# A change to a kernel

A Trainium2 kernel in Tile. Each change is traced through the code before it is run; then its result is given, and at the end why.

## The inputs

From the reference program:

~~~python
D_MODEL = 1024
BATCH = 1
SEQ = 2048
DEPTH = 1
EXPAND = 2
D_MIX = EXPAND * D_MODEL
D_FOURIER = D_MIX // 2
D_GLA = D_MIX - D_FOURIER
N_FOURIER_GROUPS = 4
FOURIER_GROUP = D_FOURIER // N_FOURIER_GROUPS
N_GLA_HEADS = 4
D_GLA_KEY = D_GLA // 2
GLA_HEAD_K = D_GLA_KEY // N_GLA_HEADS
GLA_HEAD_V = D_GLA // N_GLA_HEADS
GATE_RANK = 16
GATE_LOGIT_NORMALIZER = 16.0
CHUNK = 64
EPS = 1e-6
SPLIT_SIZES = (D_FOURIER, D_FOURIER, D_GLA_KEY, D_GLA_KEY, D_GLA, D_GLA, GATE_RANK, GATE_RANK)
D_IN_PROJ = D_FOURIER * 2 + D_GLA_KEY * 2 + D_GLA * 2 + GATE_RANK * 2
kernel_name = "hymba_fnet_bigla_adaln_encoder"
_drawn_inputs = setup_inputs
def setup_inputs(seed: int = 0) -> dict:
    key = jax.random.key(seed)
    ks = jax.random.split(key, 16)
    f32 = jnp.float32
    nrm = lambda k, shape, s: jax.random.normal(k, shape, f32) * s
    return {
        "x": nrm(ks[0], (BATCH, SEQ, D_MODEL), 1.0),
        "c": nrm(ks[1], (BATCH, D_MODEL), 1.0),
        "norm_g": 1.0 + nrm(ks[2], (DEPTH, D_MODEL), 0.02),
        "w_ada": nrm(ks[3], (DEPTH, D_MODEL, 3 * D_MODEL), D_MODEL ** -0.5),
        "b_ada": nrm(ks[4], (DEPTH, 3 * D_MODEL), 0.02),
        "w_in": nrm(ks[5], (DEPTH, D_MODEL, D_IN_PROJ), D_MODEL ** -0.5),
        "w_fmap": nrm(ks[6], (DEPTH, N_FOURIER_GROUPS, FOURIER_GROUP, FOURIER_GROUP), FOURIER_GROUP ** -0.5),
        "w_af": nrm(ks[7], (DEPTH, GATE_RANK, D_GLA_KEY), GATE_RANK ** -0.5),
        "b_af": nrm(ks[8], (DEPTH, D_GLA_KEY), 0.1),
        "w_ab": nrm(ks[9], (DEPTH, GATE_RANK, D_GLA_KEY), GATE_RANK ** -0.5),
        "b_ab": nrm(ks[10], (DEPTH, D_GLA_KEY), 0.1),
        "gla_norm_g": 1.0 + nrm(ks[11], (DEPTH, D_GLA), 0.02),
        "w_out": nrm(ks[12], (DEPTH, D_MIX, D_MODEL), D_MIX ** -0.5),
        "final_g": 1.0 + nrm(ks[13], (D_MODEL,), 0.02),
    }
def setup_inputs(seed=0):
    import zlib
    import numpy as np
    out = dict(_drawn_inputs(seed))
    spreads = {}
    factors = {'norm_g': 3.886, 'b_af': 4.513, 'b_ab': 3.995, 'gla_norm_g': 8.0, 'final_g': 2.733}
    for name, (base, spread) in spreads.items():
        noise = np.random.default_rng([zlib.crc32(name.encode()), seed]).standard_normal(out[name].shape)
        drawn = base * np.exp(spread * noise) if base else spread * noise
        out[name] = __import__('jax').numpy.asarray(drawn.astype(out[name].dtype))
    for name, factor in factors.items():
        out[name] = (out[name] * factor).astype(out[name].dtype)
    return out
~~~

## The kernel

This version passes the check below. Parts that the changes do not touch are left out, as marked.

~~~python
import math
from contextlib import ExitStack
import numpy as np
import concourse.bass as bass
import concourse.bacc as bacc
import concourse.tile as tile
from concourse import mybir
from concourse._compat import with_exitstack
from concourse.bass_utils import run_bass_kernel_spmd
F32 = mybir.dt.float32
F32R = mybir.dt.float32r
BF16 = mybir.dt.bfloat16
U8 = mybir.dt.uint8
AF = mybir.ActivationFunctionType
ALU = mybir.AluOpType
PSUM = bass.MemoryType.PSUM
DRAM = bass.MemoryType.DRAM
P = 128
L = 2048
D = 1024
KT = D // P
NG = 4
WC = 264
EPS = 1e-6
SLOT = {0: (8, None), 8: (9, None), 4: (10, 11), 2: (13, 15), 6: (12, 14),
        5: (1, 5), 3: (0, 4), 1: (3, 7), 7: (2, 6)}
PAIRS = [(0, 8), (1, 2), (3, 4), (5, 6), (7,)]
@with_exitstack
def hybrid_kernel(ctx, tc, i, out):
    nc = tc.nc
    V, S, G, T = nc.vector, nc.scalar, nc.gpsimd, nc.tensor
    def load(dst, src):
        nc.sync.dma_start(dst, src)
    def store(dst, src):
        nc.sync.dma_start(dst, src)
    def split(hi, lo, src):
        S.activation(hi, src, AF.Copy)
        V.tensor_tensor(lo, src, hi.bitcast(F32), ALU.subtract)
    def mm3(ps, terms):
        n = 3 * len(terms)
        k = 0
        for (ah, al, bh, bl) in terms:
            for a, b in ((ah, bh), (ah, bl), (al, bh)):
                T.matmul(ps, a, b, start=(k == 0), stop=(k == n - 1))
                k += 1
    dram = ctx.enter_context(tc.tile_pool(name="dram", bufs=1, space=DRAM))
    qd_ = dram.tile([P, 8, 4, 256], F32, name="q_d")
    kd_ = dram.tile([P, 8, 4, 256], F32, name="k_d")
    vd_ = dram.tile([16, P, 4 * WC], F32, name="v_d")
    rd_ = dram.tile([P, 16, 8, P], F32, name="r_d")
    yd_ = dram.tile([P, 16, 8, P], F32, name="yf_d")
    gd_ = dram.tile([P, L], F32, name="g_d")
    sd_ = dram.tile([16, 2, P, 256], F32, name="sb_d")
    fd_ = dram.tile([P, NG, 1024], F32, name="fold_d")
    gt_ = dram.tile([P, D], F32, name="gate_d")
    wd_ = dram.tile([16, P, D], F32, name="wo_d")
    od_ = dram.tile([16, 2, P, 512], F32, name="ob_d")
    cp = ctx.enter_context(tc.tile_pool(name="const", bufs=1))
    ident = cp.tile([P, P], F32, name="ident")
    ones = cp.tile([P, P], F32, name="ones")
    gs = cp.tile([P, KT], F32, name="gs")
    shift = cp.tile([P, KT], F32, name="shift")
    cact = cp.tile([P, KT], F32, name="cact")
    mhalf = cp.tile([P, 4], F32, name="mhalf")
    gcol = cp.tile([P, KT], F32, name="gcol")
    V.memset(ones[:], 1.0)
    V.memset(mhalf[:], -0.5)
    big = ctx.enter_context(tc.tile_pool(name="big", bufs=8))
    def big_tile(name):
        return big.tile([P, 4096], F32R, tag="big", name=name)
    def big_f32(name):
        return big.tile([P, 4096], F32, tag="big", name=name)
    ph1 = ExitStack()
    wp = ph1.enter_context(tc.tile_pool(name="w", bufs=3, side="right"))
    sp = ph1.enter_context(tc.tile_pool(name="stage", bufs=2, side="right"))
    pj = ph1.enter_context(tc.tile_pool(name="pj", bufs=3, space=PSUM, side="right"))
    fstack = ExitStack()
    up = fstack.enter_context(tc.tile_pool(name="u", bufs=1))
    pf = fstack.enter_context(tc.tile_pool(name="pf", bufs=1, space=PSUM))
    def pj_tile():
        return pj.tile([P, 512], F32, tag="pj", name="pj")
    def load_w_half(src, cols, h, pool=None):
        if pool is None:
            stg = sp.tile([P, 4, WC], F32, tag="wst", name="wst", bufs=1)
        else:
            stg = pool.tile([P, 4, 256], F32, tag="wst0", name="wst", bufs=2)
        load(stg[:, :, 0:cols], src[:, 4 * h:4 * h + 4, :])
        hi = wp.tile([P, 4, WC], F32R, tag="whi", name="whi")
        lo = wp.tile([P, 4, WC], F32R, tag="wlo", name="wlo")
        split(hi[:, :, 0:cols], lo[:, :, 0:cols], stg[:, :, 0:cols])
        return hi, lo
    def load_w(src, cols):
        return [load_w_half(src, cols, h) for h in range(2)]
    def stage_tile():
        return sp.tile([P, 512], F32, tag="st", name="st")
    def evac_q(blk, dst, scale, c, b, ps):
        s = stage_tile()
        S.activation(s[:], ps, AF.Copy, scale=scale)
        store(dst[:, 2 * b:2 * b + 2, 2 * (blk % 2) + c, :], s[:].rearrange("p (a t) -> p a t", a=2))
    hT = []
    with ExitStack() as st_stack:
        st = st_stack.enter_context(tc.tile_pool(name="start", bufs=2))
        ccol = st.tile([P, KT], F32, name="ccol", bufs=1)
        bcol = st.tile([P, KT, 2], F32, name="bcol", bufs=1)
        ng = st.tile([P, KT], F32, name="ng", bufs=1)
# ... lines 106 to 109 left out
        load(gcol[:], i["gla_g"])
        S.activation(cact[:], ccol[:], AF.Silu)
        def new_h(b):
            hT.append(tuple(big_tile(f"hT_{n}{b}")[:].rearrange("p (k t) -> p k t", k=KT) for n in ("hi", "lo")))
            return hT[b]
        def modulate(hi, lo, x, k, n):
            g_, s_ = gs[:, k:k + 1], shift[:, k:k + 1]
            if n != 512 and k in (1, 3, 5, 7):
                V.tensor_scalar(x, x, g_, s_, ALU.mult, ALU.add)
                V.tensor_copy(hi, x)
                V.tensor_tensor(lo, x, hi.bitcast(F32), ALU.subtract)
                return
            S.activation(hi, x, AF.Identity, bias=s_, scale=g_)
            if n == 512:
                rest = st.tile([P, 512], F32, tag="rest", name="rest")
                S.activation(rest[:], hi.bitcast(F32), AF.Identity, bias=s_, scale=-1.0)
                V.scalar_tensor_tensor(lo, x, g_, rest[:], ALU.mult, ALU.add)
            else:
                V.tensor_scalar(x, x, g_, s_, ALU.mult, ALU.add)
                V.tensor_tensor(lo, x, hi.bitcast(F32), ALU.subtract)
        def load_rows(tt):
            xr = st.tile([P, D], F32, tag="xr", name="xr", bufs=2)
            load(xr[:], i["x"][tt * P:(tt + 1) * P, :])
            return xr
        def rms(xr, pin=False):
            ms = st.tile([P, 2], F32, tag="ms", name="ms", bufs=4)
            sq = S.activation(xr[:], xr[:], AF.Square, accum_out=ms[:, 0:1])
            if pin:
                tc.keep_in_program_order(sq)
            G.tensor_scalar(ms[:, 1:2], ms[:, 0:1], 1.0 / D, EPS, ALU.mult, ALU.add)
            rs = st.tile([P, 1], F32, tag="rs", name="rs", bufs=4)
            G.tensor_tensor(rs[:], ms[:, 1:2], mhalf[:, 0:1], ALU.pow)
            return rs
        def load_x(hb):
            b, o = hb // 2, (hb % 2) * 256
            xb = st.tile([P, KT, 256], F32, tag="xb", name="xb", bufs=2)
            load(xb[:], i["xT"][b][:, :, o:o + 256])
            return xb
        def bcast_rstd(pair):
            rb = pf.tile([P, 256], F32, tag="pq", name="rb", bufs=2)
            for t in range(2):
                T.matmul(rb[:, t * P:(t + 1) * P], pair[t][:, 0:1].to_broadcast([P, P]), ident[:],
                         start=True, stop=True)
            return rb
        xt = up.tile([P, KT, 512], F32, tag="U", name="xt")
        ada = [big_f32(f"ada{j}") for j in range(4)]
        fin = big_f32("fold_in")
        fout = big_f32("fold_out")
        tabs = fin[:, 0:1024].rearrange("p (k w) -> p k w", k=2)
        wf = fin[:, 1024:3072].rearrange("p (g k d) -> p g k d", g=NG, k=2)
        def ada_block(j):
            return ada[j // 2][:, (j % 2) * 2048:(j % 2 + 1) * 2048].rearrange("p (k w) -> p k w", k=KT)
        wst0 = []
        def load_wst(h):
            stg = st.tile([P, 4, 256], F32, tag="wst0", name="wst", bufs=2)
            load(stg[:], i["w_in"][0][:, 4 * h:4 * h + 4, :])
            wst0.append(stg)
        for n in range(2):
            load(xt[:, 4 * n:4 * n + 4], i["xT"][0][:, 4 * n:4 * n + 4])
        load(tabs, i["chtab"].rearrange("k p w -> p k w"))
        load(wf[:, 0:2], i["w_fmap"][0:2].rearrange("g (k p) d -> p g k d", p=P))
        load(wf[:, 2:4], i["w_fmap"][2:4].rearrange("g (k p) d -> p g k d", p=P))
        load(ada_block(0), i["w_ada"][0])
        load_wst(0)
        load(ada_block(1), i["w_ada"][1])
        load(ada_block(2), i["w_ada"][2])
        load(ada_block(3), i["w_ada"][3])
        load_wst(1)
        load(ada_block(4), i["w_ada"][4])
        load(ada_block(5), i["w_ada"][5])
        load(ada_block(6), i["w_ada"][6])
        load(ada_block(7), i["w_ada"][7])
        rows = [load_rows(4), load_rows(5)]
        xb = load_x(2)
        def split_wst(h):
            hi = wp.tile([P, 4, WC], F32R, tag="whi", name="whi")
            lo = wp.tile([P, 4, WC], F32R, tag="wlo", name="wlo")
            S.activation(hi[:, :, 0:256], wst0[h][:], AF.Copy)
            KO(V.tensor_tensor(lo[:, :, 0:256], wst0[h][:], hi[:, :, 0:256].bitcast(F32), ALU.subtract))
            w_u0.append((hi, lo))
        p8 = st_stack.enter_context(tc.tile_pool(name="p8", bufs=1, space=PSUM))
        def fold(g):
            for w in range(2):
                ps = p8.tile([P, 2, 256], F32, tag="fold", name="fold")
                for ct in range(2):
                    for k in range(2):
                        T.matmul(ps[:, ct, :], tabs[:, k, w * 256 + ct * P:w * 256 + (ct + 1) * P], wf[:, g, k, :],
                                 start=(k == 0), stop=(k == 1))
                S.activation(fout[:, (2 * g + w) * 512:(2 * g + w + 1) * 512], ps[:].rearrange("p c d -> p (c d)"),
                             AF.Copy)
        KO = tc.keep_in_program_order
        w_u0 = []
        ssum = st.tile([P, 512], F32, tag="ssum", name="ssum", bufs=1)
        for k in range(KT):
# ... lines 204 to 206 left out
            sq = st.tile([P, 512], F32, tag="rest", name="sq")
            S.activation(sq[:], xt[:, k, :], AF.Square)
            KO(V.tensor_tensor(ssum[:], ssum[:], sq[:], ALU.add))
        b1 = st.tile([P, KT], F32, name="b1", bufs=1)
        KO(V.tensor_scalar(b1[:], bcol[:, :, 1], 1.0, None, ALU.add))
        fold(0)
        ss = pf.tile([P, 4], F32, tag="pq", name="ss", bufs=2)
        for t in range(4):
            T.matmul(ss[:, t:t + 1], ssum[:, t * P:(t + 1) * P], ones[:, 0:1], start=True, stop=True)
        ms0 = st.tile([P, 4], F32, name="ms0", bufs=1)
        rs0 = st.tile([P, 4], F32, name="rs0", bufs=1)
        rb0 = st.tile([P, 512], F32, name="rb0", bufs=1)
        accs = {}
        def accum(j):
            wa = ada_block(j)
            acc = accs[j] = st.tile([P, 256], F32, tag="acc", name="acc")
            if False:
                G.tensor_scalar(acc[:], wa[:, 0], cact[:, 0:1], None, ALU.mult)
                for k in range(1, KT):
                    G.tensor_scalar(wa[:, k], wa[:, k], cact[:, k:k + 1], None, ALU.mult)
                    G.tensor_tensor(acc[:], acc[:], wa[:, k], ALU.add)
                return
            KO(V.tensor_scalar(acc[:], wa[:, 0], cact[:, 0:1], None, ALU.mult))
            for k in range(1, KT):
                KO(V.scalar_tensor_tensor(acc[:], wa[:, k], cact[:, k:k + 1], acc[:], ALU.mult, ALU.add))
        hi0, lo0 = new_h(0)
        u_ps = [pj_tile() for _ in range(3)] + [pf.tile([P, 512], F32, tag="mp", name="quad", bufs=2)]
        V.tensor_scalar(ms0[:], ss[:], 1.0 / D, EPS, ALU.mult, ALU.add)
        G.tensor_tensor(rs0[:], ms0[:], mhalf[:], ALU.pow)
        rbp = pf.tile([P, 512], F32, tag="pq", name="rbp", bufs=2)
        for t in range(4):
            T.matmul(rbp[:, t * P:(t + 1) * P], rs0[:, t:t + 1].to_broadcast([P, P]), ident[:], start=True, stop=True)
        S.activation(rb0[:], rbp[:], AF.Copy)
        accum(0)
        split_wst(0)
        fold(1)
        for j in range(KT):
            wa = ada_block(j)
            cps = pf.tile([P, 2], F32, tag="pq", name="cps", bufs=2)
            for w in range(2):
                if j in (2, 4, 6):
                    for k in range(KT):
                        T.matmul(cps[:, w:w + 1], wa[:, k, w * P:(w + 1) * P], cact[:, k:k + 1],
                                 start=(k == 0), stop=(k == KT - 1))
                else:
# ... lines 252 to 254 left out
            KO(V.scalar_tensor_tensor(gs[:, j:j + 1], cps[:, 1:2], b1[:, j:j + 1], ng[:, j:j + 1], ALU.add, ALU.mult))
            g_, s_ = gs[:, j:j + 1], shift[:, j:j + 1]
            hi, lo = hi0[:, j, :], lo0[:, j, :]
            KO(S.activation(hi, xt[:, j, :], AF.Identity, bias=s_, scale=g_))
            rest = st.tile([P, 512], F32, tag="rest", name="rest")
            KO(S.activation(rest[:], hi.bitcast(F32), AF.Identity, bias=s_, scale=-1.0))
            for n in {0: (1,), 1: (3,), 3: (5,), 5: (7,)}.get(j, ()):
                accum(n)
            KO(V.scalar_tensor_tensor(lo, xt[:, j, :], g_, rest[:], ALU.mult, ALU.add))
            if j == 2:
                split_wst(1)
            if j == 5:
                pair = [rms(x, True) for x in rows]
            wh, wl = (x[:, j % 4, 0:256] for x in w_u0[j // 4])
            for t in range(4):
                ts_ = slice(t * P, (t + 1) * P)
                for n, (a, b) in enumerate(((hi[:, ts_], wh), (hi[:, ts_], wl), (lo[:, ts_], wh))):
                    T.matmul(u_ps[t][:, 0:256], a, b, start=(j == 0 and n == 0), stop=(j == KT - 1 and n == 2))
        for g in range(2, NG):
            fold(g)
        for hb in range(2, 8):
            b, o = hb // 2, (hb % 2) * 256
            if hb % 2 == 0:
                new_h(b)
            if hb == 5:
                store(fd_, fout[:].rearrange("p (g w) -> p g w", g=NG))
            if hb > 2:
                rows, xb = [load_rows(2 * hb), load_rows(2 * hb + 1)], load_x(hb)
                pair = [rms(x) for x in rows]
            rb = bcast_rstd(pair)
            if hb == 2:
                for k in range(KT):
                    V.tensor_tensor(xb[:, k], xb[:, k], rb[:], ALU.mult)
            else:
                rbs = st.tile([P, 1, 256], F32, tag="rbs", name="rbs")
                S.activation(rbs[:, 0], rb[:], AF.Copy)
                for n in range(2):
                    xh = xb[:, 4 * n:4 * n + 4]
                    G.tensor_tensor(xh, xh, rbs[:].to_broadcast([P, 4, 256]), ALU.mult)
            for k in range(KT):
                modulate(hT[b][0][:, k, o:o + 256], hT[b][1][:, k, o:o + 256], xb[:, k, :], k, 256)
    def proj_tok(src, cols, evac, w=None, first=0):
        w = w or load_w(src, cols)
        for tt in range(first, 16):
            b, o = tt // 4, (tt % 4) * P
            ps = pj_tile()
            mm3(ps[:, 0:cols],
                [(hT[b][0][:, k, o:o + P], hT[b][1][:, k, o:o + P],
                  w[k // 4][0][:, k % 4, 0:cols], w[k // 4][1][:, k % 4, 0:cols]) for k in range(KT)])
            evac(tt, ps[:, 0:cols])
    def proj_col(src, evac, first=0):
        w = load_w(src, 256)
        for b in range(first, 4):
            for c in range(2):
                ps = pj_tile()
                cs = slice(c * P, (c + 1) * P)
                mm3(ps[:],
                    [(w[k // 4][0][:, k % 4, cs], w[k // 4][1][:, k % 4, cs],
                      hT[b][0][:, k, :], hT[b][1][:, k, :]) for k in range(KT)])
                evac(c, b, ps[:])
    def do_q(blk, dst, scale, first=0):
        proj_col(i["w_in"][blk], lambda c, b, ps: evac_q(blk, dst, scale, c, b, ps), first)
    def do_r(blk):
        def evac(c, b, ps):
            s = stage_tile()
            V.tensor_copy(s[:], ps)
            store(rd_[:, 4 * b:4 * b + 4, 2 * (blk - 12) + c, :], s[:].rearrange("p (a t) -> p a t", a=4))
        proj_col(i["w_in"][blk], evac)
    def do_v(j):
        def evac(tt, ps):
            s = stage_tile()
            S.activation(s[:, 0:WC], ps, AF.Copy)
            store(vd_[tt, :, j * WC:(j + 1) * WC], s[:, 0:WC])
        proj_tok(i["w_v"][j], WC, evac)
    fp = None
    fconst = {}
    def stage1(U, h):
        hs = slice(h * P, (h + 1) * P)
        Tt = fp.tile([P, 8, P], F32, tag="T", name="T")
        r, t, c = math.sqrt(0.5), math.tan(math.pi / 8), math.cos(math.pi / 8)
        def X(a, b=None):
            return U[:, a:(a + 1 if b is None else b), hs]
        def W(a, b=None):
            return Tt[:, a:(a + 1 if b is None else b), :]
        def add(o, a, b):
            V.tensor_tensor(o, a, b, ALU.add)
        def sub(o, a, b):
            V.tensor_tensor(o, a, b, ALU.subtract)
        def fma(o, a, s, b):
            V.scalar_tensor_tensor(o, a, s, b, ALU.mult, ALU.add)
        def fms(o, a, s, b):
            V.scalar_tensor_tensor(o, a, s, b, ALU.mult, ALU.subtract)
        add(W(0, 8), X(0, 8), X(8, 16))
        sub(X(0, 8), X(0, 8), X(8, 16))
# ... lines 349 to 383 left out
    def fold_maps(g):
        stg = fp.tile([P, 2, 2, 256], F32, tag="T", name="wmst")
        load(stg[:].rearrange("p w c d -> p (w c d)"), fd_[:, g, :])
        wm = fp.tile([P, 2, 2, 2, 256], F32R, tag="wm", name="wm")
        for w in range(2):
            split(wm[:, 0, :, w, :], wm[:, 1, :, w, :], stg[:, w])
        return wm
    def gate_sums():
        acc = fp.tile([P, D], F32, tag="T", name="gacc")
        load(acc[:], i["b_gate"])
        for k in range(KT):
            wa = fp.tile([P, D], F32, tag=("gp", "PQ")[k % 2], name="gwa")
            load(wa[:], i["w_gate"][k * P:(k + 1) * P, :])
            V.scalar_tensor_tensor(acc[:], wa[:], cact[:, k:k + 1], acc[:], ALU.mult, ALU.add)
        return acc
    def gate_row(acc):
        g = fp.tile([P, D], F32, tag="gp", name="gate")
        for h in range(2):
            ps = pf.tile([P, 512], F32, tag="mp", name="gps", bufs=2)
            tc.keep_in_program_order(T.matmul(ps[:], ones[:], acc[:, h * 512:(h + 1) * 512], start=True, stop=True))
            S.activation(g[:, h * 512:(h + 1) * 512], ps[:], AF.Copy)
        store(gt_, g[:])
    def scale_out_weights(ks):
        g = fp.tile([P, D], F32, tag="gp", name="gater")
        load(g[:], gt_)
        for k in ks:
            w = fp.tile([P, 2, D], F32, tag="PQ", name="wos")
            load(w[:], i["w_out"][k * P:(k + 2) * P, :].rearrange("(a p) d -> p a d", p=P))
            for a in range(2):
                if k < 8:
                    G.tensor_tensor(w[:, a], w[:, a], g[:], ALU.mult)
                else:
                    V.scalar_tensor_tensor(w[:, a], w[:, a], gcol[:, k + a - 8:k + a - 7], g[:], ALU.mult, ALU.mult)
            store(wd_[k:k + 2].rearrange("a p d -> p a d"), w[:])
    def fourier(g, U, Z):
# ... lines 419 to 422 left out
        for pair in PAIRS:
            np_ = len(pair)
            PQ = fp.tile([P, 2, 2, 2, 2, P], F32R, tag="PQ", name="PQ")
            for j, l1 in enumerate(pair):
                a, bq = SLOT[l1]
                gp = fp.tile([P, 2, 2, 256], F32R, tag="gp", name="gp")
                if l1 == 0:
                    split(gp[:, 0, 0, :], gp[:, 1, 0, :], U[:, a, :])
                else:
                    tt = fp.tile([P, 2, 2, 256], F32, tag="T", name="tw")
                    c_, s_, n_ = (tw[:, l1 - 1, q:q + 1] for q in range(3))
                    if l1 == 8:
                        V.tensor_scalar(tt[:, 0, 0, :], U[:, a, :], c_, None, ALU.mult)
                        V.tensor_scalar(tt[:, 0, 1, :], U[:, a, :], s_, None, ALU.mult)
                    else:
                        V.tensor_scalar(tt[:, 1, 0, :], U[:, a, :], c_, None, ALU.mult)
                        V.tensor_scalar(tt[:, 1, 1, :], U[:, a, :], s_, None, ALU.mult)
                        V.scalar_tensor_tensor(tt[:, 0, 0, :], U[:, bq, :], n_, tt[:, 1, 0, :], ALU.mult, ALU.add)
                        V.scalar_tensor_tensor(tt[:, 0, 1, :], U[:, bq, :], c_, tt[:, 1, 1, :], ALU.mult, ALU.add)
                    split(gp[:, 0], gp[:, 1], tt[:, 0])
                pq = pf.tile([P, 2, 2, P], F32, tag="pq", name="pq", bufs=2)
                for ct in range(2):
                    cs = slice(ct * P, (ct + 1) * P)
                    terms = [(gp[:, 0, 0, cs], gp[:, 1, 0, cs], thi[:, 128:384], tlo[:, 128:384])]
                    if l1 != 0:
                        terms.append((gp[:, 0, 1, cs], gp[:, 1, 1, cs], thi[:, 0:256], tlo[:, 0:256]))
                    mm3(pq[:, ct].rearrange("p a t -> p (a t)"), terms)
                split(PQ[:, 0, :, :, j, :], PQ[:, 1, :, :, j, :], pq[:])
            def terms_of(w, q, dt):
                ds_ = slice(dt * P, (dt + 1) * P)
                res = []
                for ct in range(2):
                    if np_ == 2:
                        m = [PQ[:, hl, ct, q, :, :] for hl in range(2)]
                    else:
                        m = [PQ[:, hl, ct, :, 0, :] for hl in range(2)]
                    res.append((wm[:, 0, ct, w, ds_], wm[:, 1, ct, w, ds_], m[0], m[1]))
                return res
            for dt in range(2):
                zv = Z[:, dt, :].rearrange("p (l s) -> p s l", s=16)
                A = pf.tile([P, 2, 2, P], F32, tag="mp", name="mapA", bufs=2)
# ... lines 464 to 475 left out
                cm = fp.tile([P, 4, 2, P], F32, tag="T", name="cm")
                S.activation(cm[:, 0, 0:np_, :], bv, AF.Copy)
                V.tensor_tensor(cm[:, 1, 0:np_, :], av, cm[:, 0, 0:np_, :], ALU.add)
                V.tensor_tensor(cm[:, 2, 0:np_, :], av, cm[:, 0, 0:np_, :], ALU.subtract)
                V.tensor_tensor(z1, z1, cm[:, 1, 0:np_, :], ALU.mult)
                V.tensor_tensor(z2, z2, cm[:, 2, 0:np_, :], ALU.mult)
        for dt in range(2):
            store(yd_[:, :, 2 * g + dt, :], Z[:, dt, :].rearrange("p (s t) -> p s t", t=P))
    def do_u(g, w=None):
        U = up.tile([P, 16, 256], F32, tag="U", name="U")
        def evac(tt, ps):
            S.activation(U[:, tt, :], ps, AF.Copy)
        if g == 0:
            for t in range(4):
                evac(t, u_ps[t][:, 0:256])
        proj_tok(i["w_in"][g], 256, evac, w, 4 if g == 0 else 0)
        return U
    def do_z(g):
        Z = fp.tile([P, 2, L], F32, tag="Z", name="Z")
        def evac(c, b, ps):
            S.activation(Z[:, c, b * 512:(b + 1) * 512], ps, AF.Silu)
        proj_col(i["w_in"][4 + g], evac)
        return Z
    others = [[lambda: do_q(8, qd_, P ** -0.5), lambda: do_q(9, qd_, P ** -0.5)],
              [lambda: do_q(10, kd_, 1.0), lambda: do_q(11, kd_, 1.0)],
              [lambda: do_v(0), lambda: do_v(1)],
              [lambda: do_v(2), lambda: do_v(3)]]
    for g in range(NG):
        U = do_u(g, w_u0 if g == 0 else None)
        if fp is None:
            fp = fstack.enter_context(tc.tile_pool(name="f", bufs=1))
            thi = fp.tile([P, 384], F32R, name="thi")
            tlo = fp.tile([P, 384], F32R, name="tlo")
            tw = fp.tile([P, 8, 3], F32, name="tw")
            tt = fp.tile([P, 384], F32, tag="T", name="tabstg")
# ... lines 511 to 514 left out
        Z = do_z(g)
        fourier(g, U, Z)
        if g == 0:
            acc = gate_sums()
        if g in (1, 2):
            scale_out_weights(([4, 6, 8], [10, 12, 14])[g - 1])
        for f in others[g]:
            f()
        if g == 0:
            gate_row(acc)
            scale_out_weights([0, 2])
    fstack.close()
    gc = ctx.enter_context(tc.tile_pool(name="gconst", bufs=1))
    pg = ctx.enter_context(tc.tile_pool(name="pg", bufs=1, space=PSUM))
    gb = ph1.enter_context(tc.tile_pool(name="gback", bufs=1, side="right"))
    wab = [gc.tile([P, 512], F32R, name="wabf"), gb.tile([P, 512], F32R, name="wabb")]
    reset = gc.tile([P, 512], BF16, name="reset", bufs=1)
    mask = gc.tile([P, 256], U8, name="mask", bufs=1)
    V.memset(reset[:], 1.0)
    V.memset(reset[:].rearrange("p (c j) -> p c j", j=64)[:, :, 0:1], 0.0)
    with tc.tile_pool(name="ginit", bufs=1) as gi:
        sel = gi.tile([P, 2], F32, name="sel")
        load(sel[:], i["sel"])
        mf = gi.tile([P, 256], F32, name="mf")
        load(mf[:], i["mask"])
        V.tensor_copy(mask[:], mf[:])
        for h in range(2):
            cs = slice(h * 512, (h + 1) * 512)
            wst = gi.tile([P, 512], F32, name="wabs")
            load(wst[:], i["w_ab"][:, cs])
            hi = gi.tile([P, 512], F32R, name="wabhi")
            lo = gi.tile([P, 512], F32, name="wablo")
            split(hi[:], lo[:], wst[:])
            V.tensor_scalar(lo[:], lo[:], sel[:, 0:1], None, ALU.mult)
            V.scalar_tensor_tensor(wab[h][:], hi[:].bitcast(F32), sel[:, 1:2], lo[:], ALU.mult, ALU.add)
        for q in range(4):
            gl = gi.tile([P, 4, 32], F32, name="gl")
            load(gl[:], vd_[4 * q:4 * q + 4, :, D:D + 32].rearrange("s p c -> p s c"))
            g3 = gi.tile([P, 4, 3, 32], F32, name="g3")
            for j in range(3):
                V.tensor_copy(g3[:, :, j, :], gl[:])
            ps = pg.tile([P, 512], F32, tag="tr", name="gtr")
            for t in range(4):
                T.transpose(ps[0:96, t * P:(t + 1) * P], g3[:, t].rearrange("p a c -> p (a c)"), ident[:])
            gt = gi.tile([P, 512], F32, name="gt")
            S.activation(gt[0:96, :], ps[0:96, :], AF.Copy)
            V.tensor_copy(gt[96:128, :].rearrange("p (a t) -> p a t", a=4),
                          ones[96:128, :].rearrange("p (a t) -> p a t", a=1).to_broadcast([32, 4, P]))
            store(gd_[:, q * 512:(q + 1) * 512], gt[:])
    gp_ = ctx.enter_context(tc.tile_pool(name="gla", bufs=2))
    def gates(blk):
        gf = gp_.tile([P, 256], F32, name="gf", bufs=1)
        load(gf[:], gd_[:, blk * 256:(blk + 1) * 256])
        gt = gp_.tile([P, 256], F32R, tag="gt", name="gt")
        S.activation(gt[:], gf[:], AF.Copy)
        V.tensor_tensor(gt[32:64, :], gf[32:64, :], gt[32:64, :].bitcast(F32), ALU.subtract)
        return gt
    def pin_exp_ln(ins):
        with tc.issue_after(ins):
            S.preload_act_table_set("natural_log_exp_and_others")
    def prework(d, blk, hp, gt):
        qi = gp_.tile([P, 512], F32, tag="qi", name="qi")
        load(qi[:], qd_[:, blk, 2 * hp:2 * hp + 2, :].rearrange("p h t -> p (h t)"))
        ki = gp_.tile([P, 512], F32, tag="ki", name="ki")
        load(ki[:], kd_[:, blk, 2 * hp:2 * hp + 2, :].rearrange("p h t -> p (h t)"))
        lg = pg.tile([P, 512], F32, tag="lg", name="lg")
# ... lines 581 to 583 left out
        a = gp_.tile([P, 512], F32, tag="pa", name="pa", bufs=1)
        b = gp_.tile([P, 512], F32, tag="pb", name="pb", bufs=1)
        ab = S.activation(a[:], lg[:], AF.Abs)
        if d == 1 and blk == 7 and hp == 0:
            pin_exp_ln(ab.ins)
        S.activation(a[:], a[:], AF.Exp, scale=-1.0)
        S.activation(a[:], a[:], AF.Ln, bias=1.0)
        V.scalar_tensor_tensor(a[:], lg[:], 0.0, a[:], ALU.min, ALU.subtract)
        if d == 0:
            V.tensor_tensor_scan(b[:], reset[:], a[:], 0.0, ALU.mult, ALU.add)
# ... lines 594 to 598 left out
        sm = gp_.tile([P, 6, 8], F32, tag="sm", name="sm")
# ... lines 600 to 602 left out
        S.activation(eref, ref, AF.Exp, scale=1.0 / 16)
        V.tensor_tensor(b8, b8, sm[:, 0, :, None].to_broadcast([P, 8, 64]), ALU.subtract)
        S.activation(a[:], b[:], AF.Exp, scale=1.0 / 16)
        V.tensor_copy(ekl, a8[:, :, ls])
# ... lines 607 to 612 left out
        Q = gp_.tile([P, 4, 192], F32, tag="Q", name="Q")
        K = gp_.tile([P, 4, 192], F32, tag="K", name="K")
        def slots(X):
            return X[:].rearrange("p g (c j) -> p g c j", j=64)
        def four(x):
            return x[:].rearrange("p (g c j) -> p g c j", c=2, j=64)
        def bc(x):
            return x.rearrange("p (g c o) -> p g c o", c=2, o=1).to_broadcast([P, 4, 2, 64])
# ... lines 621 to 624 left out
        def eb(c):
            return e2[:, :, c:c + 1].to_broadcast([P, 4, 64])
# ... lines 627 to 629 left out
    def scores(d, pre, s):
        qi, ki, Q, K, _ = pre
        ps = pg.tile([P, 2, 192], F32, tag="sc", name="sc")
        kof, qof = (0, 128) if d == 0 else (64, 0)
        for h in range(2):
            g = 2 * h + s
            c0 = h * 256 + s * P
            T.matmul(ps[:, h, 0:128], ki[:, c0:c0 + P], qi[:, c0:c0 + P], start=True, stop=True)
            T.matmul(ps[:, h, 128:192], K[:, g, kof:kof + P], Q[:, g, qof:qof + 64], start=True, stop=True)
        return ps
    def update(d, pre, s, v, state, first):
        K, dec = pre[3], pre[4]
        kof = 64 if d == 0 else 0
        tp = pg.tile([P, 512], F32, tag="tr", name="ktr")
        kth = gp_.tile([P, 2, P], F32R, tag="kth", name="kth", bufs=1)
        ktl = gp_.tile([P, 2, P], F32R, tag="ktl", name="ktl", bufs=1)
# ... lines 646 to 648 left out
        up_ = pg.tile([P, 2, 256], F32, tag="big", name="upd", bufs=2)
        for h in range(2):
            hs = slice(h * 256, (h + 1) * 256)
            mm3(up_[:, h, :], [(kth[:, h, :], ktl[:, h, :], v[0][:, hs], v[1][:, hs])])
        for h in range(2):
# ... lines 654 to 659 left out
    def load_v(sc, hp):
        v = gp_.tile([P, 512], F32, tag="v", name="v", bufs=2)
        load(v[:], vd_[sc, :, hp * 512:(hp + 1) * 512])
        vh = gp_.tile([P, 512], F32R, tag="vh", name="vh")
        vl = gp_.tile([P, 512], F32R, tag="vl", name="vl")
        S.activation(vh[:], v[:], AF.Copy)
        G.tensor_tensor(vl[:], v[:], vh[:].bitcast(F32), ALU.subtract)
        return vh, vl
    def states():
        return [gp_.tile([P, 2, 256], F32, tag=f"state{h}", name=f"state{h}", bufs=1) for h in range(2)]
    st_b = states()
    gt_next = gates(7)
    for blk in range(7, -1, -1):
# ... lines 673 to 675 left out
        for hp in range(2):
            pre = prework(1, blk, hp, gt)
            for s in (1, 0):
# ... lines 679 to 681 left out
                sb = gp_.tile([P, 2, P], F32, tag="S", name="sb")
                S.activation(sb[:], ps[:, :, 0:128], AF.Copy)
                V.tensor_copy(sb[64:128, :, 0:64], ps[64:128, :, 128:192])
                store(sd_[sc, hp], sb[:].rearrange("p h t -> p (h t)"))
                if sc != 15:
                    ob = pg.tile([P, 2, 256], F32, tag="big", name="ob", bufs=2)
# ... lines 688 to 690 left out
                    obs = gp_.tile([P, 512], F32, tag="o", name="obs")
                    S.activation(obs[:], ob[:].rearrange("p h t -> p (h t)"), AF.Copy)
                    store(od_[sc, hp], obs[:])
                if sc != 0:
# ... lines 695 to 697 left out
    def core_fwd(sc, pre, st_f):
        s = sc % 2
        os_ = []
        for hp in range(2):
            v = load_v(sc, hp)
            sb = gp_.tile([P, 2, P], F32, tag="S", name="sf")
# ... lines 704 to 707 left out
            sh = gp_.tile([P, 2, P], F32R, tag="sh", name="sh", bufs=1)
            sl = gp_.tile([P, 2, P], F32R, tag="sl", name="sl", bufs=1)
            split(sh[:], sl[:], sb[:])
            on = pg.tile([P, 2, 256], F32, tag="big", name="on", bufs=2)
            for h in range(2):
                hs = slice(h * 256, (h + 1) * 256)
                for k, (a_, b_) in enumerate(((sh, v[0]), (sh, v[1]), (sl, v[0]))):
                    T.matmul(on[:, h, :], a_[:, h, :], b_[:, hs], start=(k == 0), stop=(sc == 0 and k == 2))
                if sc != 0:
                    T.matmul(on[:, h, :], pre[hp][2][:, 2 * h + s, 0:128], st_f[hp][:, h, :],
                             start=False, stop=True)
            o = gp_.tile([P, 512], F32, tag="o", name="o")
            onf = on[:].rearrange("p h t -> p (h t)")
# ... lines 721 to 724 left out
            else:
                V.tensor_copy(o[:], onf)
            os_.append(o)
        return os_
    st_f = states()
# ... lines 730 to 734 left out
    def split_out_weights(j, stages):
        hi, lo = big_tile(f"wo_hi{j}"), big_tile(f"wo_lo{j}")
        wo.append((hi, lo))
        for m in range(4):
            w = stages[m % len(stages)]()
            load(w, wd_[4 * j + m])
            cs = slice(m * D, (m + 1) * D)
            S.activation(hi[:, cs], w, AF.Copy)
            (G if m in (1, 3) else V).tensor_tensor(lo[:, cs], w, hi[:, cs].bitcast(F32), ALU.subtract)
    def st_io():
        return op.tile([P, D], F32, tag="io", name="wot", bufs=1)[:]
    def st_w(tag):
        pool = sp if tag == "wst" else wp
        def make():
            t = pool.tile([P, 4 * WC], F32, tag=tag, name="wot", **({"bufs": 1} if tag == "wst" else {}))
            return t[:, 0:D]
        return make
# ... lines 752 to 754 left out
    op = ctx.enter_context(tc.tile_pool(name="out", bufs=2, side="right"))
    po = ctx.enter_context(tc.tile_pool(name="po", bufs=3, space=PSUM, side="right"))
    def st_io2():
        return op.tile([P, D], F32, tag="io2", name="wot", bufs=1)[:]
    def rstd(ss, n, width):
        r = op.tile([P, 4], F32, tag="rstd", name="rstd", bufs=4)
        G.tensor_scalar(r[:, 0:n], ss, 1.0 / width, EPS, ALU.mult, ALU.add)
        G.tensor_tensor(r[:, 0:n], r[:, 0:n], mhalf[:, 0:n], ALU.pow)
        return r
    def load_sr(sc):
        sr = op.tile([P, 8, P], F32, tag="sr", name="sr", bufs=1)
        load(sr[:], rd_[:, sc])
        pin_exp_ln(S.activation(sr[:], sr[:], AF.Silu).ins)
        return sr
    def tail_fwd(sc, os_, sr):
        halves = []
        for hp in range(2):
            o = os_[hp]
            ss = op.tile([P, 2], F32, tag="ss", name="ss", bufs=4)
            for h in range(2):
                jk = op.tile([P, 256], BF16, tag="jk", name="jk", bufs=1)
                S.activation(jk[:], o[:, h * 256:(h + 1) * 256], AF.Square, accum_out=ss[:, h:h + 1])
            r = rstd(ss[:], 2, 256)
            for h in range(2):
                V.tensor_scalar(o[:, h * 256:(h + 1) * 256], o[:, h * 256:(h + 1) * 256], r[:, h:h + 1], None,
                                ALU.mult)
            tp = pg.tile([P, 4, P], F32, tag="tr", name="otr")
# ... lines 782 to 785 left out
            hi = op.tile([P, 4, P], F32R, tag="ghi", name="ghi", bufs=3)
            lo = op.tile([P, 4, P], F32R, tag="glo", name="glo", bufs=3)
            split(hi[:], lo[:], y)
            halves.append((hi, lo))
        return halves
    def load_yf(sc):
        yf = []
        for hp in range(2):
            y = op.tile([P, 4, P], F32, tag="y", name="y", bufs=1)
            load(y[:], yd_[:, sc, 4 * hp:4 * hp + 4, :])
            hi = op.tile([P, 4, P], F32R, tag="fhi", name="fhi", bufs=3)
            lo = op.tile([P, 4, P], F32R, tag="flo", name="flo", bufs=2)
            split(hi[:], lo[:], y[:])
            yf.append((hi, lo))
        return yf
    def out_tile(sc, ygh, yf=None):
        ys = (yf or load_yf(sc)) + ygh
        x = op.tile([P, D], F32, tag="io", name="xr", bufs=1)
        load(x[:], i["x"][sc * P:(sc + 1) * P, :])
        ps = [po.tile([P, 512], F32, tag="po", name="po") for _ in range(2)]
        ss = op.tile([P, 2], F32, tag="ss", name="ss", bufs=4)
        def products(k, n, first, last):
            j, m = divmod(k, 4)
            yh, yl = (t[:, m, :] for t in ys[j])
            for a, lows in ((yh, (0, 1)), (yl, (0,))):
                for h in n:
                    cs = slice(m * D + h * 512, m * D + (h + 1) * 512)
                    for q in lows:
                        T.matmul(ps[h][:], a, wo[j][q][:, cs], start=(first and a is yh and q == 0),
                                 stop=(last and a is yl))
        def residual(n):
            xs = x[:, n * 512:(n + 1) * 512]
            V.tensor_tensor(xs, xs, ps[n][:], ALU.add)
            S.activation(ps[n][:], xs, AF.Square, accum_out=ss[:, n:n + 1])
        if sc == 15:
            for k in range(12):
                products(k, (0, 1), k == 0, False)
            for n in range(2):
                for k in range(12, 16):
                    products(k, (n,), False, k == 15)
                residual(n)
        else:
# ... lines 828 to 832 left out
        r = rstd(ss[:, 0:1], 1, D)
        for cs in ((slice(0, 512), slice(512, D)) if sc == 15 else (slice(0, D),)):
            V.scalar_tensor_tensor(x[:, cs], x[:, cs], r[:, 0:1], fg[:, cs], ALU.mult, ALU.mult)
            (S if cs.start else nc.sync).dma_start(out[sc * P:(sc + 1) * P, cs], x[:, cs])
    sr = load_sr(0)
    yf = load_yf(0)
    split_out_weights(3, [st_io2, st_io])
    fg = op.tile([P, D], F32, tag="io2", name="fg", bufs=1)
    load(fg[:], i["final_g"])
    pending = None
    for sc in range(16):
        if sc:
            os_ = core_fwd(sc, pre, st_f)
        if sc % 2 and sc != 15:
            gt = gates(sc // 2 + 1)
            pre = [prework(0, sc // 2 + 1, hp, gt) for hp in range(2)]
        if pending is not None:
            out_tile(*pending)
        yg = tail_fwd(sc, os_, sr if sc == 0 else load_sr(sc))
        pending = (sc, yg, yf if sc == 0 else None)
    out_tile(*pending)
def _tables():
# ... lines 855 to 865 left out
    t = np.arange(P)
    mask = ((t[:, None] // 64 == t[None, :] // 64) & (t[:, None] <= t[None, :])).astype(np.float32)
    sel = np.zeros((P, 2))
    lo_rows = (t >= 64) & (t < 96) | (t == 97)
    sel[lo_rows, 0] = 1
    sel[~lo_rows & (t < 97), 1] = 1
    f = lambda z: np.ascontiguousarray(z, dtype=np.float32)
    return {"seqtab": f(seq), "tw": f(tw), "chtab": f(ch), "mask": np.concatenate([mask, mask], axis=1),
            "sel": f(sel), "ident": np.eye(P, dtype=np.float32)}
def kernel(x, c, norm_g, w_ada, b_ada, w_in, w_fmap, w_af, b_af, w_ab, b_ab, gla_norm_g, w_out, final_g):
    A = lambda z: np.ascontiguousarray(np.asarray(z))
    x, c, norm_g, w_ada, b_ada, w_in, w_fmap = map(A, (x, c, norm_g, w_ada, b_ada, w_in, w_fmap))
    w_af, b_af, w_ab, b_ab, gla_norm_g, w_out, final_g = map(
        A, (w_af, b_af, w_ab, b_ab, gla_norm_g, w_out, final_g))
    f32 = x.dtype
    col = lambda z, n: A(z.reshape(n, P).T)
    ins = _tables()
    ins["x"] = A(x[0])
# ... lines 884 to 886 left out
    ins["gla_g"] = col(gla_norm_g[0], KT)
    ss = w_ada[0, :, 0:2 * D].reshape(KT, P, 2, KT, P)
    ins["w_ada"] = A(ss.transpose(3, 1, 0, 2, 4).reshape(KT, P, KT, 256))
    ins["w_gate"] = A(w_ada[0, :, 2 * D:])
    ins["b_col"] = A(b_ada[0, 0:2 * D].reshape(2, KT, P).transpose(2, 1, 0))
    bg = np.zeros((P, D), f32)
    bg[0] = b_ada[0, 2 * D:]
    ins["b_gate"] = bg
    win = w_in[0]
    nov = np.concatenate([win[:, 0:3072], win[:, 4096:5120]], axis=1)
    ins["w_in"] = A(nov.reshape(KT, P, 16, 256).transpose(2, 1, 0, 3))
    wv = np.concatenate([win[:, 3072:4096], win[:, 5120:5152]], axis=1)
    ins["w_v"] = A(wv.reshape(KT, P, 4, WC).transpose(2, 1, 0, 3))
# ... lines 900 to 908 left out
    ins["w_out"] = w_out[0]
    ins["final_g"] = A(np.broadcast_to(final_g[None, :], (P, D)))
    nc = bacc.Bacc("TRN2", target_bir_lowering=False, num_devices=1, dynamic_dma_scratch_size=1024)
    aps, arrays = {}, {}
    for n, a in ins.items():
        arrays[f"in_{n}"] = a
        aps[n] = nc.dram_tensor(f"in_{n}", a.shape, mybir.dt.from_np(a.dtype), kind="ExternalInput").ap()
    o = nc.dram_tensor("out_0_dram", (L, D), F32, kind="ExternalOutput").ap()
# ... lines 917 to 921 left out
~~~

## The check

Each version is built for the chip and then run in the instruction-level simulator with its race detector on. The run must end, and the outputs must be finite and agree with the reference within bounds. A version can fail by a data race, a semaphore race, a deadlock, NaN or inf, wrong values, a read of memory that it has not written, or a refusal by the build. The simulator fills memory that was never written with NaN and refuses most reads of bytes that still belong to an earlier tile. Tile gives a tile its slot at its first write; tiles of one tag take their slots in the order in which the code first writes them, while other ready work may be reordered; a deadlock over slots is found when the kernel is built.

## Change 1, to the kernel above

~~~diff
--- before.py
+++ after.py
@@ -152,9 +152,19 @@
                          start=True, stop=True)
             return rb
         xt = up.tile([P, KT, 512], F32, tag="U", name="xt")
-        ada = [big_f32(f"ada{j}") for j in range(4)]
+        ada = [big_f32(f"ada{j}") for j in range(3)]
         fin = big_f32("fold_in")
         fout = big_f32("fold_out")
+        wq = big_tile("wq")[:].rearrange("p (a k w) -> p a k w", a=2, k=KT)
+        wqst = []
+        def load_wq(h):
+            stg = st.tile([P, 4, 256], F32, tag="xr", name="wqst", bufs=2)
+            load(stg[:], i["w_in"][8][:, 4 * h:4 * h + 4, :])
+            wqst.append(stg)
+        def split_wq(h):
+            hi, lo = (wq[:, a, 4 * h:4 * h + 4] for a in range(2))
+            S.activation(hi, wqst[h][:], AF.Copy)
+            G.tensor_tensor(lo, wqst[h][:], hi.bitcast(F32), ALU.subtract)
         tabs = fin[:, 0:1024].rearrange("p (k w) -> p k w", k=2)
         wf = fin[:, 1024:3072].rearrange("p (g k d) -> p g k d", g=NG, k=2)
         def ada_block(j):
@@ -173,14 +183,13 @@
         load_wst(0)
         load(ada_block(1), i["w_ada"][1])
         load(ada_block(2), i["w_ada"][2])
+        load_wq(0)
         load(ada_block(3), i["w_ada"][3])
         load_wst(1)
         load(ada_block(4), i["w_ada"][4])
         load(ada_block(5), i["w_ada"][5])
-        load(ada_block(6), i["w_ada"][6])
-        load(ada_block(7), i["w_ada"][7])
-        rows = [load_rows(4), load_rows(5)]
-        xb = load_x(2)
+        load_wq(1)
+        hi0, lo0 = new_h(0)
         def split_wst(h):
             hi = wp.tile([P, 4, WC], F32R, tag="whi", name="whi")
             lo = wp.tile([P, 4, WC], F32R, tag="wlo", name="wlo")
@@ -220,16 +229,10 @@
         def accum(j):
             wa = ada_block(j)
             acc = accs[j] = st.tile([P, 256], F32, tag="acc", name="acc")
-            if False:
-                G.tensor_scalar(acc[:], wa[:, 0], cact[:, 0:1], None, ALU.mult)
-                for k in range(1, KT):
-                    G.tensor_scalar(wa[:, k], wa[:, k], cact[:, k:k + 1], None, ALU.mult)
-                    G.tensor_tensor(acc[:], acc[:], wa[:, k], ALU.add)
-                return
             KO(V.tensor_scalar(acc[:], wa[:, 0], cact[:, 0:1], None, ALU.mult))
             for k in range(1, KT):
                 KO(V.scalar_tensor_tensor(acc[:], wa[:, k], cact[:, k:k + 1], acc[:], ALU.mult, ALU.add))
-        hi0, lo0 = new_h(0)
+        q_ps = [pf.tile([P, 512], F32, tag=t, name="q0", bufs=2) for t in ("mp", "pq")]
         u_ps = [pj_tile() for _ in range(3)] + [pf.tile([P, 512], F32, tag="mp", name="quad", bufs=2)]
         V.tensor_scalar(ms0[:], ss[:], 1.0 / D, EPS, ALU.mult, ALU.add)
         G.tensor_tensor(rs0[:], ms0[:], mhalf[:], ALU.pow)
@@ -239,6 +242,7 @@
         S.activation(rb0[:], rbp[:], AF.Copy)
         accum(0)
         split_wst(0)
+        split_wq(0)
         fold(1)
         for j in range(KT):
             wa = ada_block(j)
@@ -261,8 +265,16 @@
             for n in {0: (1,), 1: (3,), 3: (5,), 5: (7,)}.get(j, ()):
                 accum(n)
             KO(V.scalar_tensor_tensor(lo, xt[:, j, :], g_, rest[:], ALU.mult, ALU.add))
+            if j == 1:
+                ada.append(big_f32("ada3"))
+                load(ada_block(6), i["w_ada"][6])
+                load(ada_block(7), i["w_ada"][7])
             if j == 2:
                 split_wst(1)
+            if j == 3:
+                split_wq(1)
+                rows = [load_rows(4), load_rows(5)]
+                xb = load_x(2)
             if j == 5:
                 pair = [rms(x, True) for x in rows]
             wh, wl = (x[:, j % 4, 0:256] for x in w_u0[j // 4])
@@ -270,6 +282,12 @@
                 ts_ = slice(t * P, (t + 1) * P)
                 for n, (a, b) in enumerate(((hi[:, ts_], wh), (hi[:, ts_], wl), (lo[:, ts_], wh))):
                     T.matmul(u_ps[t][:, 0:256], a, b, start=(j == 0 and n == 0), stop=(j == KT - 1 and n == 2))
+            for c in range(2):
+                cs = slice(c * P, (c + 1) * P)
+                for n, (a, b) in enumerate(((wq[:, 0, j, cs], hi), (wq[:, 1, j, cs], hi), (wq[:, 0, j, cs], lo))):
+                    T.matmul(q_ps[c][:], a, b, start=(j == 0 and n == 0), stop=(j == KT - 1 and n == 2))
+        for c in range(2):
+            evac_q(8, qd_, P ** -0.5, c, 0, q_ps[c][:])
         for g in range(2, NG):
             fold(g)
         for hb in range(2, 8):
@@ -496,7 +514,7 @@
             S.activation(Z[:, c, b * 512:(b + 1) * 512], ps, AF.Silu)
         proj_col(i["w_in"][4 + g], evac)
         return Z
-    others = [[lambda: do_q(8, qd_, P ** -0.5), lambda: do_q(9, qd_, P ** -0.5)],
+    others = [[lambda: do_q(8, qd_, P ** -0.5, 1), lambda: do_q(9, qd_, P ** -0.5)],
               [lambda: do_q(10, kd_, 1.0), lambda: do_q(11, kd_, 1.0)],
               [lambda: do_v(0), lambda: do_v(1)],
               [lambda: do_v(2), lambda: do_v(3)]]
~~~

### Trace

1. The diff, hunk by hunk.
- Hunk 1: `ada` starts with 3 tiles of tag "big" instead of 4; new tile `wq` (tag "big", `[P, 2, 8, 256]` F32R); `load_wq` stages `w_in[8]` in tag "xr" (bufs 2); `split_wq` writes `wq` on ScalarE and GpSimd.
- Hunk 2: `load_wq(0)`, `load_wq(1)` added; loads of ada blocks 6, 7, `rows`, `xb` removed here; `new_h(0)` moved up.
- Hunk 3: dead `if False` block removed; `q_ps[0]` on PSUM tag "mp", `q_ps[1]` on PSUM tag "pq" (both bufs 2).
- Hunk 4: `split_wq(0)` added.
- Hunk 5: `ada3` made and loaded at j == 1; `split_wq(1)`, `rows`, `xb` at j == 3.
- Hunk 6: six matmuls per j into `q_ps`, one group per c over j = 0..7; two `evac_q` calls after the loop.
- Hunk 7: `do_q(8, ...)` starts at b = 1.

2. Tag "big", 8 slots, in order of first write. `fin` (load of `tabs`), `ada0` (block 0), `ada1` (block 2), `ada2` (block 4), `fout` (`fold(0)`), `wq` (`split_wq(0)`), `hT_hi0` and `hT_lo0` at j = 0. That is 8 slots. `ada3` at j = 1 is the ninth tile and needs a release.

3. Which tile frees a slot for `ada3`? `ada0` holds blocks 0 and 1. Block 0 is read by `accum(0)` before the loop, and block 1 by `accum(1)`, called at j = 0 through `{0: (1,), ...}`. The direct matmul on `wa` runs only under `if j in (2, 4, 6)`. The else branch (lines 252 to 254) is left out and is not guessed at; at j ≤ 1 it precedes the load in the code anyway. So `ada0` has no reader after the load, and `ada3` takes its slot. Block 7 is read by `accum(7)` at j = 5, block 6 at j = 6, both after the load.

4. Later "big" tiles. After the loop `ada1`, `ada2`, `ada3`, `wq` are free, and `fin` after `fold(3)`: five slots. `new_h(1)` and `new_h(2)` take four; `fout` is stored at `hb == 5`, before `new_h(3)` at hb = 6. Eight `hT` tiles fit in the end.

5. Tag "xr", 2 slots, 4 × 256 × 4 = 4096 bytes, equal to `[P, D]` F32. Write order: `wqst[0]`, `wqst[1]`, `rows[0]`, `rows[1]`. `split_wq(0)` releases the first before the loop, and `split_wq(1)` at j = 3 releases the second on the line above `load_rows(4)`. The rows are first read by `rms` at j = 5. SBUF use does not grow.

6. Who writes `wq` before it is read? `split_wq(0)` writes k = 0..3 of both halves before j = 0; `split_wq(1)` writes k = 4..7 at j = 3, and `wq[:, 0, 4, cs]` is first read at j = 4. GpSimd's operands `lo`, `wqst[h]`, `hi` all lie in SBUF, which is the memory it can reach. The matmul has `wq[:, a, j, cs]` as 128 × 128 stationary, `hi` as 128 × 512 moving, and a 512-column fp32 output, one bank.

7. PSUM space. Tags stay pj 3, mp 2, pq 2, fold 1: 8 banks, with no new tag.

8. Tag "mp", 2 slots. `u_ps[3]` is first written at j = 0 (t = 3), `q_ps[0]` just after it. Both are held through j = 7. No printed line makes a third "mp" tile in the startup block, so two slots serve two tiles.

9. Tag "pq", 2 slots, in order of first write.
- `ss` takes slot A and is read by `V.tensor_scalar(ms0[:], ss[:], ...)`, then free.
- `rbp` takes a slot and is read by `S.activation(rb0[:], rbp[:], AF.Copy)`, then free.
- `cps` of j = 0 takes a slot; its printed last reader is the `gs[:, 0:1]` line.
- `q_ps[1]` is first written at the end of j = 0 and holds one slot until `evac_q` after j = 7.
- `cps` of j = 1..7 then share the one remaining slot.

10. Does one slot for `cps` close a cycle? `cps`(j+1) waits for the release of `cps`(j), whose reader is the VectorE `gs[:, j:j + 1]` line. That line needs `cps`(j), `b1`, `ng`, none of which waits on trip j+1. At j = 1: `cps`(1) needs a free slot; `q_ps[1]` needs `gs[:, 0]` through `hi`, so `cps`(0) has been read and its slot comes free. At j = 4 the eight accumulating matmuls per column write `cps`(4) after `cps`(3) is released. At j = 7 the same holds. The chain runs forward only. `rb` at hb = 2 follows in code and finds the `cps`(7) slot or the `q_ps[1]` slot. The tag serialises more but does not block.

11. Accumulation bits. The Trainium skill, PSUM — Partial Sum Buffer, states that a first matmul clears the written-bits of its whole bank on the 32-partition quadrants it writes. Each `q_ps[c]` is its own tile in its own bank, with `start=(j == 0 and n == 0)` once and 24 matmuls in the group; `cps` starts fall in the other "pq" bank. The sums stay intact.

12. What value does `hi0` hold? In the loop: `S.activation(hi, xt[:, j, :], AF.Identity, bias=s_, scale=g_)`. Is `xt` scaled by `rb0` first? No printed line reads `rb0`, so the reader lies in lines 252 to 254, which are left out. The `u_ps` matmuls and every later `proj_col` with b = 0 read these same `hi0`, `lo0` with no further scaling, so they are the final `hT[0]`, and the new matmuls read them after the lines that write trip j.

13. The q values. Old path: `proj_col(w_in[8])`, b = 0, terms (wh, hh), (wh, hl), (wl, hh) over k = 0..7. New path: (wh, hi), (wl, hi), (wh, lo) over j = 0..7, the same three products. `evac_q(8, qd_, P ** -0.5, c, 0, ...)` stores `qd_[:, 0:2, c, :]`, since `2 * (8 % 2) + c = c`. `do_q(8, ..., 1)` passes `first = 1` and covers b = 1..3, rows 2..7. Every element of heads 0 and 1 is written once.

14. Queue neighbours. `evac_q` uses `stage_tile()` from `sp`, open since `ph1`. On the sync queue the `ada3` loads wait for `accum(1)`, whose input, block 1, was loaded earlier in the code. `load_rows(5)` waits for `split_wq(1)`, whose input `wqst[1]` was also issued earlier. On ScalarE the copy of `split_wq(1)` sits among pinned activations and needs only that load; writing `wq[:, :, 4:8]` touches bytes no earlier matmul reads. The removed `if False` block issued nothing and carried no wait.

15. Weighing. No step reaches a fault. The tight places are slot counts: "big" is full at 8 when `ada3` arrives, "mp" is full at 2, and "pq" keeps one slot for `cps`. The riskiest new access is `load(ada_block(6), ...)` into a ninth "big" tile, closed by `accum(1)` at j = 0, the last printed read of `ada0`. A slot deadlock at build time is the most likely failure if one exists, but the forecast is a pass.

Verdict before the run: it passes the check (chance of passing: 77 in 100).

### Result

The version passed the check.

## Why change 1 passed

A near version read memory that it had not written, or went out of bounds:

~~~text
RuntimeError: Attempt to read data for sbuf tensor wq_116 (id: 22) accessed memory that's uninitialized
~~~

From that version to this one:

~~~diff
--- before.py
+++ after.py
@@ -243,4 +243,5 @@
         accum(0)
         split_wst(0)
+        split_wq(0)
         fold(1)
         for j in range(KT):
@@ -266,5 +267,4 @@
             KO(V.scalar_tensor_tensor(lo, xt[:, j, :], g_, rest[:], ALU.mult, ALU.add))
             if j == 1:
-                split_wq(0)
                 ada.append(big_f32("ada3"))
                 load(ada_block(6), i["w_ada"][6])
~~~

The rule comes from the code: each slice of `wq` must be written by a line that comes before the first matmul reading it. The new matmuls read `wq[:, 0, j, cs]` and `wq[:, 1, j, cs]` on every trip, from j = 0. The only writer is `split_wq(h)`, which fills `wq[:, a, 4 * h:4 * h + 4]`.

Here `split_wq(0)` stands before `for j in range(KT):` and fills k = 0..3. `split_wq(1)` at `j == 3` fills k = 4..7, one trip before j = 4 reads k = 4.

The near version called `split_wq(0)` under `if j == 1:`. At j = 0 nothing had written `wq`, and a write later in the code cannot feed an earlier read. The message names `wq_116` as uninitialized but no instruction; the reader is likely the first `T.matmul(q_ps[c][:], a, b, ...)` at j = 0, on `wq[:, 0, 0, cs]`.

The slots also hold. Tag "big" has `bufs=8` and eight tiles written by j = 0; `ada3` is loaded at j = 1, after `accum(1)` at j = 0, the last printed read of `ada0`. On tag "pq", `q_ps[1]` keeps one of two slots and `cps` cycles through the other. The chip was not run.

The trace in hindsight. Step 6 decided it: `split_wq(0)` writes k = 0..3 before j = 0, and `split_wq(1)` writes k = 4..7 before j = 4. Step 15 named the `ada3` load as the riskiest access; the near version broke on `wq` instead, the place step 6 closed. Steps 3, 9, 10 and 12 rested partly on left-out lines: the else branch, other readers of `cps`, and the reader of `rb0`. The result settles the slot doubt of step 15, since the build found no deadlock on "big", "mp" or "pq", and the value doubt of step 12 within the check's bounds.

To carry over. When a change adds a reader inside a loop of a tile filled in parts, list the slice each trip reads, starting at the first trip, and find for each a write that comes earlier in the code.
